# Rescheduling of the SSD chunk pipeline and of the attention head pipeline, with the weight low-part subtraction moved to one engine

A Trainium2 kernel in Tile, reviewed for correctness before it was run.

## The reference

~~~python
import math
import jax, jax.numpy as jnp
from jax import lax
import numpy as np
D_MODEL = 1024
BATCH = 1
SEQ = 512
DEPTH = 1
ATTN_HEADS = 8
ATTN_HEAD_DIM = 64
ATTN_V_DIM = 2 * ATTN_HEAD_DIM
Q_BLOCK = 128
NUM_BUCKETS = 32
MAX_DISTANCE = 128
SSM_EXPAND = 2
SSM_D_INNER = SSM_EXPAND * D_MODEL
SSM_HEAD_DIM = 64
SSM_HEADS = SSM_D_INNER // SSM_HEAD_DIM
SSM_GROUPS = 4
SSM_HEADS_PER_GROUP = SSM_HEADS // SSM_GROUPS
SSM_STATE = 128
SSM_CONV = 4
SSM_CHUNK = 128
D_FF = 2816
FFN_CONV = 3
RMS_EPS = 1e-6
SUBLN_EPS = 1e-5
Q_COLS = ATTN_HEADS * 2 * ATTN_HEAD_DIM
K_COLS = ATTN_HEADS * 2 * ATTN_HEAD_DIM
V_COLS = ATTN_HEADS * ATTN_V_DIM
Z_COLS = SSM_D_INNER
BC_COLS = SSM_GROUPS * SSM_STATE
XBC_COLS = SSM_D_INNER + 2 * BC_COLS
DT_COLS = SSM_HEADS
GATE_COLS = 2 * D_MODEL
IN_COLS = Q_COLS + K_COLS + V_COLS + Z_COLS + XBC_COLS + DT_COLS + GATE_COLS
kernel_name = "hybrid_diffattn_mamba2_gated_convffn"
def rms_norm(x, g, eps=RMS_EPS):
    xf = x.astype(jnp.float32)
    y = xf * lax.rsqrt(jnp.mean(xf * xf, axis=-1, keepdims=True) + eps)
    return (y * g.astype(jnp.float32)).astype(x.dtype)
def causal_dwconv(x, w, b):
    k = w.shape[0]
    y = lax.conv_general_dilated(
        x, w[:, None, :].astype(x.dtype), window_strides=(1,), padding=[(k - 1, 0)],
        dimension_numbers=('NWC', 'WIO', 'NWC'), feature_group_count=x.shape[-1])
    return y + b.astype(x.dtype)
def t5_causal_bucket(qpos, kpos):
    n = jnp.maximum(qpos[:, None] - kpos[None, :], 0)
    max_exact = NUM_BUCKETS // 2
    nf = jnp.maximum(n, 1).astype(jnp.float32)
    large = max_exact + (jnp.log(nf / max_exact) / math.log(MAX_DISTANCE / max_exact)
                         * (NUM_BUCKETS - max_exact)).astype(jnp.int32)
    large = jnp.minimum(large, NUM_BUCKETS - 1)
    return jnp.where(n < max_exact, n, large)
def diff_attention(q, k, v, lam, rel_bias):
    b, h, _, s, _ = q.shape
    n_blocks = s // Q_BLOCK
    kpos = jnp.arange(s, dtype=jnp.int32)
    def one_block(i):
        start = i * Q_BLOCK
        qb = lax.dynamic_slice_in_dim(q, start, Q_BLOCK, axis=3)
        qpos = start + jnp.arange(Q_BLOCK, dtype=jnp.int32)
        bias = jnp.take(rel_bias, t5_causal_bucket(qpos, kpos), axis=0)
        bias = jnp.transpose(bias.astype(jnp.float32), (2, 0, 1))
        logits = jnp.einsum('bhmqd,bhmkd->bhmqk', qb, k).astype(jnp.float32)
        logits = logits + bias[None, :, None]
        logits = jnp.where((qpos[:, None] >= kpos[None, :])[None, None, None], logits, -jnp.inf)
        p = jax.nn.softmax(logits, axis=-1)
        a = p[:, :, 0] - lam * p[:, :, 1]
        return jnp.einsum('bhqk,bhkv->bhqv', a.astype(v.dtype), v)
    out = lax.map(one_block, jnp.arange(n_blocks, dtype=jnp.int32))
    return jnp.transpose(out, (1, 2, 0, 3, 4)).reshape(b, h, s, v.shape[-1])
def ssd_chunked_scan(x, dt, a, bmat, cmat):
    b, s = x.shape[:2]
    nc = s // SSM_CHUNK
    g, k, p, n = SSM_GROUPS, SSM_HEADS_PER_GROUP, SSM_HEAD_DIM, SSM_STATE
    def to_chunks(t):
        return jnp.swapaxes(t.reshape((b, nc, SSM_CHUNK) + t.shape[2:]), 0, 1)
    xs = to_chunks((x * dt[..., None]).reshape(b, s, g, k, p))
    adts = to_chunks((dt * a).reshape(b, s, g, k))
    bs, cs = to_chunks(bmat), to_chunks(cmat)
    causal = jnp.tril(jnp.ones((SSM_CHUNK, SSM_CHUNK), dtype=bool))[None, :, :, None, None]
    def step(state, inp):
        xc, ac, bc, cc = inp
        cum = jnp.cumsum(ac, axis=1)
        seg = cum[:, :, None] - cum[:, None, :]
        decay = jnp.exp(jnp.where(causal, seg, -jnp.inf))
        cb = jnp.einsum('blgn,bsgn->blsg', cc, bc)
        y_diag = jnp.einsum('blsgk,bsgkp->blgkp', cb[..., None] * decay, xc)
        y_off = jnp.einsum('blgn,bgkpn->blgkp', cc, state) * jnp.exp(cum)[..., None]
        total = cum[:, -1]
        w = jnp.exp(total[:, None] - cum)
        new_state = state * jnp.exp(total)[..., None, None] + jnp.einsum(
            'bsgn,bsgkp->bgkpn', bc, xc * w[..., None])
        return new_state, y_diag + y_off
    init = jnp.zeros((b, g, k, p, n), dtype=jnp.float32)
    _, ys = lax.scan(step, init, (xs, adts, bs, cs))
    return jnp.swapaxes(ys, 0, 1).reshape(b, s, SSM_HEADS, p)
def setup_inputs(seed: int = 0) -> dict:
    key = jax.random.key(seed)
    ks = jax.random.split(key, 32)
    f32 = jnp.float32
    nrm = lambda k, shape, scale: jax.random.normal(k, shape, f32) * scale
    gain = lambda k, shape: 1.0 + 0.02 * jax.random.normal(k, shape, f32)
    L = DEPTH
    dt0 = jnp.exp(jax.random.uniform(ks[10], (L, SSM_HEADS), f32, math.log(1e-3), math.log(1e-1)))
    return {
        "x": nrm(ks[0], (BATCH, SEQ, D_MODEL), 1.0),
        "rel_bias": nrm(ks[1], (NUM_BUCKETS, ATTN_HEADS), 0.5),
        "norm_mix_g": gain(ks[2], (L, D_MODEL)),
        "w_in": nrm(ks[3], (L, D_MODEL, IN_COLS), D_MODEL ** -0.5),
        "q_norm_g": gain(ks[4], (L, ATTN_HEAD_DIM)),
        "k_norm_g": gain(ks[5], (L, ATTN_HEAD_DIM)),
        "lambda_q1": nrm(ks[6], (L, ATTN_HEAD_DIM), 0.1),
        "lambda_k1": nrm(ks[7], (L, ATTN_HEAD_DIM), 0.1),
        "lambda_q2": nrm(ks[8], (L, ATTN_HEAD_DIM), 0.1),
        "lambda_k2": nrm(ks[9], (L, ATTN_HEAD_DIM), 0.1),
        "attn_subln_g": gain(ks[11], (L, ATTN_V_DIM)),
        "conv_ssm_w": nrm(ks[12], (L, SSM_CONV, XBC_COLS), SSM_CONV ** -0.5),
        "conv_ssm_b": nrm(ks[13], (L, XBC_COLS), 0.02),
        "dt_bias": dt0 + jnp.log(-jnp.expm1(-dt0)),
        "a_log": jnp.log(jax.random.uniform(ks[14], (L, SSM_HEADS), f32, 1.0, 16.0)),
        "d_skip": gain(ks[15], (L, SSM_HEADS)),
        "ssm_norm_g": gain(ks[16], (L, SSM_D_INNER)),
        "w_proj_attn": nrm(ks[17], (L, V_COLS, D_MODEL), V_COLS ** -0.5),
        "w_proj_ssm": nrm(ks[18], (L, SSM_D_INNER, D_MODEL), SSM_D_INNER ** -0.5),
        "w_out": nrm(ks[19], (L, D_MODEL, D_MODEL), D_MODEL ** -0.5),
        "norm_ffn_g": gain(ks[20], (L, D_MODEL)),
        "w_up": nrm(ks[21], (L, D_MODEL, 2 * D_FF), D_MODEL ** -0.5),
        "conv_ffn_w": nrm(ks[22], (L, FFN_CONV, 2 * D_FF), FFN_CONV ** -0.5),
        "conv_ffn_b": nrm(ks[23], (L, 2 * D_FF), 0.02),
        "w_down": nrm(ks[24], (L, D_FF, D_MODEL), D_FF ** -0.5),
    }
def reference(x, rel_bias, norm_mix_g, w_in, q_norm_g, k_norm_g, lambda_q1, lambda_k1,
              lambda_q2, lambda_k2, attn_subln_g, conv_ssm_w, conv_ssm_b, dt_bias, a_log,
              d_skip, ssm_norm_g, w_proj_attn, w_proj_ssm, w_out, norm_ffn_g, w_up,
              conv_ffn_w, conv_ffn_b, w_down):
    b, s, _ = x.shape
    f32 = jnp.float32
    sizes = [Q_COLS, K_COLS, V_COLS, Z_COLS, XBC_COLS, DT_COLS]
    offsets = list(np.cumsum(sizes))
    for l in range(DEPTH):
        h = rms_norm(x, norm_mix_g[l])
        proj = h @ w_in[l]
        q, k, v, z, xbc, dt_raw, gate_logits = jnp.split(proj, offsets, axis=-1)
        scale = ATTN_HEAD_DIM ** -0.5
        q = rms_norm(q.reshape(b, s, ATTN_HEADS, 2, ATTN_HEAD_DIM), q_norm_g[l]) * scale
        k = rms_norm(k.reshape(b, s, ATTN_HEADS, 2, ATTN_HEAD_DIM), k_norm_g[l])
        q = jnp.transpose(q, (0, 2, 3, 1, 4))
        k = jnp.transpose(k, (0, 2, 3, 1, 4))
        v = jnp.transpose(v.reshape(b, s, ATTN_HEADS, ATTN_V_DIM), (0, 2, 1, 3))
        lam_init = 0.8 - 0.6 * math.exp(-0.3 * l)
        lam = (jnp.exp(jnp.sum(lambda_q1[l].astype(f32) * lambda_k1[l].astype(f32)))
               - jnp.exp(jnp.sum(lambda_q2[l].astype(f32) * lambda_k2[l].astype(f32)))
               + lam_init)
        o = diff_attention(q, k, v, lam, rel_bias)
        o = rms_norm(o, attn_subln_g[l], SUBLN_EPS) * (1.0 - lam_init)
        y_attn = jnp.transpose(o, (0, 2, 1, 3)).reshape(b, s, V_COLS)
        xbc = jax.nn.silu(causal_dwconv(xbc, conv_ssm_w[l], conv_ssm_b[l]))
        xs, bm, cm = jnp.split(xbc, [SSM_D_INNER, SSM_D_INNER + BC_COLS], axis=-1)
        xs = xs.reshape(b, s, SSM_HEADS, SSM_HEAD_DIM).astype(f32)
        dt = jax.nn.softplus(dt_raw.astype(f32) + dt_bias[l].astype(f32))
        a = -jnp.exp(a_log[l].astype(f32))
        y = ssd_chunked_scan(xs, dt, a,
                             bm.reshape(b, s, SSM_GROUPS, SSM_STATE).astype(f32),
                             cm.reshape(b, s, SSM_GROUPS, SSM_STATE).astype(f32))
        y = y + xs * d_skip[l].astype(f32)[:, None]
        y = y.reshape(b, s, SSM_D_INNER) * jax.nn.silu(z.astype(f32))
        y = rms_norm(y.reshape(b, s, SSM_GROUPS, SSM_D_INNER // SSM_GROUPS),
                     ssm_norm_g[l].reshape(SSM_GROUPS, SSM_D_INNER // SSM_GROUPS), SUBLN_EPS)
        y_ssm = y.reshape(b, s, SSM_D_INNER).astype(x.dtype)
        gates = jax.nn.sigmoid(gate_logits.astype(f32))
        g_attn, g_ssm = gates[..., :D_MODEL], gates[..., D_MODEL:]
        mixed = (g_attn * (y_attn @ w_proj_attn[l]).astype(f32)
                 + g_ssm * (y_ssm @ w_proj_ssm[l]).astype(f32)).astype(x.dtype)
        x = x + mixed @ w_out[l]
        h = rms_norm(x, norm_ffn_g[l])
        u = causal_dwconv(h @ w_up[l], conv_ffn_w[l], conv_ffn_b[l])
        u_gate, u_val = u[..., :D_FF], u[..., D_FF:]
        x = x + (jax.nn.silu(u_gate) * u_val) @ w_down[l]
    return x
_drawn_inputs = setup_inputs
def setup_inputs(seed=0):
    import zlib
    import numpy as np
    out = dict(_drawn_inputs(seed))
    spreads = {}
    factors = {'norm_mix_g': 2.708,
     'q_norm_g': 7.862,
     'k_norm_g': 6.774,
     'lambda_q1': 5.441,
     'lambda_k2': 8.0,
     'attn_subln_g': 6.644,
     'conv_ssm_b': 4.019,
     'd_skip': 8.0,
     'ssm_norm_g': 5.947,
     'norm_ffn_g': 4.552,
     'conv_ffn_b': 4.538}
    for name, (base, spread) in spreads.items():
        noise = np.random.default_rng([zlib.crc32(name.encode()), seed]).standard_normal(out[name].shape)
        drawn = base * np.exp(spread * noise) if base else spread * noise
        out[name] = __import__('jax').numpy.asarray(drawn.astype(out[name].dtype))
    for name, factor in factors.items():
        out[name] = (out[name] * factor).astype(out[name].dtype)
    return out
~~~

## The kernel before

This version passed the check below.

Parts that the change does not touch are left out, as marked.

~~~python
import math
from contextlib import ExitStack
import numpy as np
import concourse.bass as bass
import concourse.tile as tile
from concourse import mybir
from concourse._compat import with_exitstack
F32 = mybir.dt.float32
F32R = mybir.dt.float32r
I32 = mybir.dt.int32
AF = mybir.ActivationFunctionType
ALU = mybir.AluOpType
AX = mybir.AxisListType
PSUM = bass.MemoryType.PSUM
DRAM = bass.MemoryType.DRAM
P = 128
S = 512
D = 1024
NK = 8
NCH = 4
NG = 4
HPG = 8
NH = 8
DFF_T = 22
NEG = -1.0e30
LAM_INIT = 0.8 - 0.6 * math.exp(-0.3 * 0)
C_G1 = 0
C_CW = C_G1 + 8
C_CB = C_CW + 96
C_G2 = C_CB + 24
C_FW = C_G2 + 8
C_FB = C_FW + 132
C_SG = C_FB + 44
C_QG = C_SG + 1
C_KG = C_QG + 1
C_DK = C_KG + 1
C_NG = C_DK + 16
C_N = C_NG + 16
def _units():
    def of(g, names):
        return [(n, g) for n in names.split()]
    o = of(0, "B C x0 z0 x1 z1 x2 z2 x3 z3") + of(1, "B C x0 z0 x1 z1 x2 z2 x3 z3")
    for g in (2, 3):
        o += [(n, g - 2 if n[0] == "p" else g) for n in "B z0 C z1 p0 x0 p1 x1 p2 x2 x3 p3 z2 z3".split()]
    o += [(n, 2 if n[0] == "p" else 3) for n in "e0 e1 e2 p0 e3 p1 e4 p2 e5 p3 e6 e7".split()]
    return o + of(3, "p0 p1 p2 p3")
SSD_UNITS = _units()
SSD_AT = [(11, (12, 14, 16, 18), (12, 15, 17, 19), 21, 23),
          (22, (23, 25, 28, 31), (23, 26, 29, 32), 34, 36),
          (35, (36, 38, 41, 44), (36, 39, 42, 45), 47, 49),
          (47, (48, 50, 52, 54), (48, 51, 53, 55), 57, 58)]
class Weights:
    def __init__(self, tc, ctx, ws, ahead):
        self.nc, self.tc, self.ws, self.ahead = tc.nc, tc, ws, ahead
        self.raw = ctx.enter_context(tc.tile_pool(name="wraw", bufs=3))
        self.parts = ctx.enter_context(tc.tile_pool(name="wparts", bufs=4))
        self.at = 0
        self.ready = []
        self.pool_units = frozenset(range(71, 91))
    def load(self, ahead=None):
        nc = self.nc
        with self.tc.high_priority(offset=ahead or self.ahead):
            raw = self.raw.tile([P, 1024], F32, name="wr")
            nc.sync.dma_start(out=raw, in_=self.ws[self.at])
            hi = self.parts.tile([P, 1024], F32R, name="wh")
            nc.scalar.copy(out=hi, in_=raw)
            lo = self.parts.tile([P, 1024], F32R, name="wl")
            eng = nc.gpsimd if self.at in self.pool_units else nc.vector
            eng.tensor_sub(out=lo, in0=raw, in1=hi.bitcast(F32))
        self.at += 1
        self.ready.append((hi, lo))
    def next(self):
        if not self.ready:
            self.load()
        return self.ready.pop(0)
@with_exitstack
def block_kernel(ctx, tc, xt, ws, cols, heads, lams, relb, ident_d, ut_d, onehot_d, mline_d, out):
    nc = tc.nc
    V, A, G, T = nc.vector, nc.scalar, nc.gpsimd, nc.tensor
    const = ctx.enter_context(tc.tile_pool(name="const", bufs=1))
    small = ctx.enter_context(tc.tile_pool(name="small", bufs=4))
    dram = ctx.enter_context(tc.tile_pool(name="scratch", bufs=1, space=DRAM))
    mm = ctx.enter_context(tc.tile_pool(name="mm", bufs=3, space=PSUM))
    tpp = ctx.enter_context(tc.tile_pool(name="tpp", bufs=2, space=PSUM))
    sm_ctx = ExitStack()
    sm = sm_ctx.enter_context(tc.tile_pool(name="sm", bufs=3, space=PSUM, reuse_waits="tile"))
    def cst(name, shape, src, pool=None):
        t = (pool or const).tile(shape, F32, name=name)
        nc.sync.dma_start(out=t, in_=src)
        return t
    def rsqrt(v, out_t, n, scale=None):
        it = small.tile([P, 32], I32, name="rsi", bufs=2)[:, :n]
        y = small.tile([P, 32], F32, name="rsy", bufs=2)[:, :n]
        t = small.tile([P, 32], F32, name="rst", bufs=4)[:, :n]
        V.tensor_scalar(out=it, in0=v.bitcast(I32), scalar1=1, scalar2=None, op0=ALU.logical_shift_right)
        V.tensor_scalar(out=y.bitcast(I32), in0=it, scalar1=-1, scalar2=0x5F3759DF, op0=ALU.mult, op1=ALU.add)
        for step in range(3):
            V.scalar_tensor_tensor(out=t, in0=y, scalar=-0.5, in1=y, op0=ALU.mult, op1=ALU.mult)
            V.tensor_mul(out=t, in0=t, in1=v)
            V.scalar_tensor_tensor(out=out_t if step == 2 else y, in0=t, scalar=1.5, in1=y, op0=ALU.add, op1=ALU.mult)
    ident = const.tile([P, P], F32, name="ident")
    ones = const.tile([P, P], F32, name="ones")
    fixed = ctx.enter_context(tc.tile_pool(name="fixed", bufs=1, side="right", reuse_waits="tile"))
    pc = fixed.tile([P, C_N], F32, name="pc")
    W = Weights(tc, ctx, ws, 600)
    xg_ctx = ExitStack()
    xg_pool = xg_ctx.enter_context(tc.tile_pool(name="xg", bufs=1))
    xH = [xg_pool.tile([P, S], F32R, name=f"xH{k}") for k in range(NK)]
    xL = [xg_pool.tile([P, S], F32R, name=f"xL{k}") for k in range(NK)]
    V.memset(ones, 1.0)
    def row_scale(sqs, n, col, bc, pool, alt):
        ps = [(alt if t < 2 else tpp).tile([P, S], F32, name="sm" if t < 2 else "tp") for t in range(4)]
        for k, sq in enumerate(sqs):
            for t in range(4):
                T.matmul(ps[t][:, 0:1], lhsT=sq(t), rhs=ones[:, 0:1], start=(k == 0), stop=(k == n - 1))
        v = small.tile([P, 4], F32, name="rsv")
# ... lines 117 to 119 left out
        pb = tpp.tile([P, S], F32, name="tp")
        dg = pool.tile([P, 4, P], F32, name="diag")
# ... lines 122 to 125 left out
    r_col = fixed.tile([P, 4], F32, name="r_col")
    r_bc = const.tile([P, S], F32, name="r_bc")
    mid_ctx = ExitStack()
    with tc.tile_pool(name="x0", bufs=1, side="right", reuse_waits="tile") as x0:
        with tc.high_priority(offset=100000):
            nc.sync.dma_start(out=pc, in_=cols)
            xa = [x0.tile([P, 2, S], F32, name=f"x{k}") for k in range(NK // 2)]
            for k in range(NK // 2):
                nc.sync.dma_start(out=xa[k], in_=xt[:, 2 * k:2 * k + 2])
                if k == 1:
                    W.load(100000)
            nc.sync.dma_start(out=ident, in_=ident_d)
            def squares():
                for k in range(NK):
# ... lines 140 to 144 left out
                for k in range(NK):
                    xk = xa[k // 2][:, k % 2]
                    sq = x0.tile([P, S], F32, name="sq", bufs=4)
                    if k % 4 == 3:
                        G.tensor_mul(out=sq, in0=xk, in1=xk)
                    else:
                        A.activation(out=sq, in_=xk, func=AF.Square)
                    if k == 0:
                        tot = sq
                    else:
                        V.tensor_add(out=tot, in0=tot, in1=sq)
                yield lambda t: tot[:, t * P:(t + 1) * P]
# ... lines 157 to 161 left out
    def ctile(get, n, rH, rL):
        ps = mm.tile([P, S], F32, name="mm")
# ... lines 164 to 173 left out
    qcol = const.tile([P, 3, NCH, 32], F32, name="qcol")
    etot = const.tile([P, 32, NCH], F32, name="etot")
    cum_d = dram.tile([NG, NCH, HPG, P], F32, name="cum_d")
    ecum_d = dram.tile([32, S], F32, name="ecum_d")
    line_d = dram.tile([NH, 384], F32, name="line_d")
    ps_dt = in_ctile()
    with tc.tile_pool(name="dtp", bufs=1, side="right", reuse_waits="tile") as dp:
        def rt(name):
            return dp.tile([32, S], F32, name=name)
        nega = dp.tile([32, 1], F32, name="nega")
# ... lines 184 to 195 left out
        V.tensor_scalar(out=adt, in0=dtr, scalar1=nega[:, 0:1], scalar2=-1.0, op0=ALU.mult, op1=ALU.mult)
        for c in range(NCH):
            sl = slice(c * P, (c + 1) * P)
            V.tensor_tensor_scan(out=cum[:, sl], data0=ones[0:32, :], data1=adt[:, sl], initial=0.0,
                                 op0=ALU.mult, op1=ALU.add)
        for g in range(NG):
            nc.sync.dma_start(out=cum_d[g].rearrange("c h l -> h c l"),
                              in_=cum[g * HPG:(g + 1) * HPG, :].rearrange("h (c l) -> h c l", c=NCH))
        A.activation(out=ecum, in_=cum, func=AF.Exp)
        nc.sync.dma_start(out=ecum_d, in_=ecum)
        for c in range(NCH):
            sl = slice(c * P, (c + 1) * P)
            A.activation(out=wrow[:, sl], in_=cum[:, sl], func=AF.Exp, scale=-1.0, bias=cum[:, c * P + P - 1:c * P + P])
        nc.sync.dma_start(out=etot, in_=ecum_d.rearrange("h (c l) -> h c l", c=NCH)[:, :, P - 1].partition_broadcast(P))
        pq = sm.tile([P, S], F32, name="sm")
        for i, src in enumerate((cum, wrow, dtr)):
            for c in range(NCH):
                o = (i * NCH + c) * 32
                T.transpose(out=pq[:, o:o + 32], in_=src[:, c * P:(c + 1) * P], identity=ident[0:32, 0:32])
        A.copy(out=qcol.rearrange("p a c h -> p (a c h)"), in_=pq[:, 0:384])
    accp = mid_ctx.enter_context(tc.tile_pool(name="accp", bufs=1, side="right", reuse_waits="tile"))
    acc = [accp.tile([P, S], F32, name=f"acc{c}") for c in range(8)]
    nlam = fixed.tile([P, 16], F32, name="nlam")[:, 0:1]
    gqk = const.tile([P, 1], F32, name="gqk")
    def att_consts(bp):
        rb = bp.tile([32, 2 * NH], F32, name="xc", bufs=3)
        nc.sync.dma_start(out=rb[:, :NH], in_=relb)
        nc.sync.dma_start(out=rb[:, NH:], in_=relb[31].partition_broadcast(32))
        oh = bp.tile([32, 384], F32, name="xtok", bufs=8)
        nc.sync.dma_start(out=oh, in_=onehot_d)
        ml = bp.tile([NH, 384], F32, name="xtok", bufs=8)
        nc.sync.dma_start(out=ml, in_=mline_d)
        V.tensor_sub(out=rb[:, :NH], in0=rb[:, :NH], in1=rb[:, NH:])
        lm = bp.tile([P, 4, 64], F32, name="xtok", bufs=8)
        nc.sync.dma_start(out=lm, in_=lams.partition_broadcast(P))
        lp = bp.tile([P, 2, 64], F32, name="xtok", bufs=8)
        V.tensor_mul(out=lp, in0=lm[:, 0::2, :], in1=lm[:, 1::2, :])
        ls = small.tile([P, 2], F32, name="ls", bufs=1)
# ... lines 234 to 239 left out
        def line():
            pl = sm.tile([P, S], F32, name="sm")
            T.matmul(pl[0:NH, 0:384], lhsT=rb[:, :NH], rhs=oh, start=True, stop=True)
            V.tensor_add(out=ml, in0=ml, in1=pl[0:NH, 0:384])
            nc.sync.dma_start(out=line_d, in_=ml)
        return line
    ssd_ctx = ExitStack()
    sp = ssd_ctx.enter_context(tc.tile_pool(name="ssd", bufs=2, side="right", reuse_waits="tile"))
    groups = [{} for _ in range(NG)]
    at = {}
    def conv_tile(ct, dst):
        ps = in_ctile()
        raw = sp.tile([P, S + 3], F32, name="raw")
        G.memset(raw[:, 0:3], 0.0)
        V.tensor_mul(out=raw[:, 3:], in0=ps, in1=r_bc)
        w = [hw[:, ct * 4 + j:ct * 4 + j + 1] for j in range(4)]
        A.activation(out=dst, in_=raw[:, 3:], func=AF.Identity, scale=w[3], bias=hw[:, 96 + ct:97 + ct])
        for j in (2, 1, 0):
            V.scalar_tensor_tensor(out=dst, in0=raw[:, j:j + S], scalar=w[j], in1=dst, op0=ALU.mult, op1=ALU.add)
        A.activation(out=raw[:, 0:S], in_=dst, func=AF.Tanh)
        V.scalar_tensor_tensor(out=dst, in0=raw[:, 0:S], scalar=1.0, in1=dst, op0=ALU.add, op1=ALU.mult)
    def flip(src):
        tp = mm.tile([P, S], F32, name="mm")
        for c in range(NCH):
            T.transpose(out=tp[:, c * P:(c + 1) * P], in_=src[:, c * P:(c + 1) * P], identity=ident)
        return tp
    def tokens_b(st):
        tp = flip(st["B"])
        st["Bt"] = sp.tile([P, NCH, P], F32, name="Bt")
        A.copy(out=st["Bt"].rearrange("p c n -> p (c n)"), in_=tp)
    def tokens_x(g, j, xc):
        tp = flip(xc)
        for c in range(NCH):
            for m in range(2):
                h = g * HPG + 2 * j + m
                A.activation(out=groups[g]["x"][c][:, (2 * j + m) * 64:(2 * j + m + 1) * 64],
                             in_=tp[:, c * P + m * 64:c * P + (m + 1) * 64], func=AF.Copy, scale=qcol[:, 2, c, h:h + 1])
    def unit(n, name, g):
        kind, j = name[0], int(name[1]) if len(name) > 1 else 0
        st = groups[g]
        if kind == "B":
            st["B"] = sp.tile([P, S], F32, name="Bc")
            conv_tile(16 + g, st["B"])
            at.setdefault(n + (2 if n else 4), []).append(lambda: tokens_b(st))
        elif kind == "C":
            st["C"] = sp.tile([P, S], F32, name="Cc")
            conv_tile(20 + g, st["C"])
        elif kind == "x":
            if j == 0:
                st["x"] = [sp.tile([P, S], F32, name="xtok", bufs=8) for _ in range(NCH)]
                st["Y"] = sp.tile([P, 4, S], F32, name="Y")
            xc = sp.tile([P, S], F32, name="xc", bufs=3)
            conv_tile(4 * g + j, xc)
            A.activation(out=st["Y"][:, j], in_=xc, func=AF.Copy, scale=pc[:, C_DK + 4 * g + j:C_DK + 4 * g + j + 1])
            at.setdefault(n + (3 if n < 4 else 2), []).append(lambda: tokens_x(g, j, xc))
        elif kind == "z":
            if j == 0:
                st["z"] = sp.tile([P, 4, S], F32, name="sz")
# ... lines 298 to 300 left out
            zt = sp.tile([P, S], F32, name="raw")
            A.activation(out=zt, in_=zs, func=AF.Tanh)
            V.scalar_tensor_tensor(out=zs, in0=zt, scalar=1.0, in1=zs, op0=ALU.add, op1=ALU.mult)
        elif kind == "e":
            if j % 4 == 0:
                gates.append(sp.tile([P, 4, S], F32, name="Y" if j else "sz"))
            ps = in_ctile()
            gt = gates[-1][:, j % 4]
            V.tensor_mul(out=gt, in0=ps, in1=r_bc)
            A.activation(out=gt, in_=gt, func=AF.Tanh, scale=0.5)
        else:
            h, l = W.next()
            for i in range(2):
                c = 2 * j + i
                ps = ctile(lambda k: (h[:, (i * 4 + k) * P:(i * 4 + k + 1) * P], l[:, (i * 4 + k) * P:(i * 4 + k + 1) * P]),
                           4, lambda k: st["yH"][:, k, :], lambda k: st["yL"][:, k, :])
                if g == 0:
                    A.copy(out=acc[c], in_=ps)
                else:
                    V.tensor_add(out=acc[c], in0=acc[c], in1=ps)
                if g == NG - 1:
                    V.scalar_tensor_tensor(out=acc[c], in0=gates[c // 4][:, c % 4], scalar=1.0, in1=acc[c],
                                           op0=ALU.add, op1=ALU.mult)
    gates = []
    h3 = lambda t: t.rearrange("p (h d) -> p h d", h=HPG)
    j4 = lambda t: t.rearrange("p (j l) -> p j l", j=4)
    def chunk_pre(g, c):
        st = groups[g]
        cs = slice(c * P, (c + 1) * P)
        dec = sp.tile([P, HPG, P], F32, name="dec", bufs=3)
        nc.sync.dma_start(out=dec, in_=cum_d[g, c].partition_broadcast(P))
        for h in range(HPG):
            A.activation(out=dec[:, h], in_=dec[:, h], func=AF.Relu, scale=-1.0,
                         bias=qcol[:, 0, c, g * HPG + h:g * HPG + h + 1])
        A.activation(out=dec, in_=dec, func=AF.Exp, scale=-1.0)
        pcb = sm.tile([P, S], F32, name="sm")[:, :P]
        T.matmul(pcb, lhsT=st["B"][:, cs], rhs=st["C"][:, cs], start=True, stop=True)
        cb = sp.tile([P, P], F32, name="cb")
        V.tensor_mul(out=cb, in0=pcb, in1=ut)
        V.tensor_mul(out=dec, in0=dec, in1=cb.unsqueeze(1).to_broadcast([P, HPG, P]))
        st["dec", c] = dec
        if c < NCH - 1:
            xw = st["xw", c] = sp.tile([P, S], F32, name="xw")
            G.tensor_mul(out=h3(xw), in0=h3(st["x"][c]),
                         in1=qcol[:, 1, c, g * HPG:(g + 1) * HPG].unsqueeze(2).to_broadcast([P, HPG, 64]))
        if c > 0:
            ec = st["ec", c] = sp.tile([P, 4, P], F32, name="ec")
            for m in range(2):
                nc.sync.dma_start(out=ec[m * 64:(m + 1) * 64], in_=bass.AP(
                    tensor=ecum_d.tensor, offset=ecum_d.offset + (g * HPG + m) * S + c * P,
                    ap=[[0, 64], [2 * S, 4], [1, P]]))
    def chunk_state(g, c):
        st = groups[g]
        cs = slice(c * P, (c + 1) * P)
        if c > 0:
            state = st["state"]
            yo = sm.tile([P, S], F32, name="sm")
            for j in range(4):
                T.matmul(yo[:, j * P:(j + 1) * P], lhsT=state[:, j * P:(j + 1) * P], rhs=st["C"][:, cs],
                         start=True, stop=True)
            t2 = sp.tile([P, 4, P], F32, name="t2")
            V.tensor_mul(out=t2, in0=j4(yo), in1=st["ec", c])
            G.tensor_add(out=st["Y"][:, :, cs], in0=st["Y"][:, :, cs], in1=t2)
        if c < NCH - 1:
            pst = sm.tile([P, S], F32, name="sm")
            T.matmul(pst, lhsT=st["Bt"][:, c], rhs=st["xw", c], start=True, stop=True)
            ns = sp.tile([P, S], F32, name="state")
            if c == 0:
                A.copy(out=ns, in_=pst)
            else:
                G.tensor_mul(out=h3(ns), in0=h3(state),
                             in1=etot[:, g * HPG:(g + 1) * HPG, c:c + 1].to_broadcast([P, HPG, 64]))
                V.tensor_add(out=ns, in0=ns, in1=pst)
            st["state"] = ns
    def chunk_out(g, c):
        st = groups[g]
        cs = slice(c * P, (c + 1) * P)
        Y, dec, xk = st["Y"], st["dec", c], st["x"][c]
        yd = sm.tile([P, S], F32, name="sm")
        for h in range(HPG):
            T.matmul(yd[(h % 2) * 64:(h % 2) * 64 + 64, (h // 2) * P:(h // 2 + 1) * P],
                     lhsT=xk[:, h * 64:(h + 1) * 64], rhs=dec[:, h], start=True, stop=True)
        V.tensor_add(out=Y[:, :, cs], in0=Y[:, :, cs], in1=j4(yd))
        G.tensor_mul(out=Y[:, :, cs], in0=Y[:, :, cs], in1=st["z"][:, :, cs])
        sq = sp.tile([P, 4, P], F32, name="t2")
        A.activation(out=sq, in_=Y[:, :, cs], func=AF.Square)
        V.tensor_add(out=sq[:, 0:2], in0=sq[:, 0:2], in1=sq[:, 2:4])
        sm4 = st["sq", c] = sp.tile([P, P], F32, name="sq4")
        V.tensor_add(out=sm4, in0=sq[:, 0], in1=sq[:, 1])
    def chunk_stat(g, c):
        st = groups[g]
        if c == 0:
            st["stat"] = tpp.tile([P, S], F32, name="tp")
        T.matmul(st["stat"][:, c:c + 1], lhsT=st["sq", c], rhs=ones[:, 0:1], start=True, stop=True)
        if c == NCH - 1:
            v = small.tile([P, 4], F32, name="ssv", bufs=2)
            V.tensor_scalar(out=v, in0=st["stat"][:, 0:4], scalar1=1.0 / S, scalar2=1e-5, op0=ALU.mult, op1=ALU.add)
            rs = small.tile([P, 4], F32, name="ssr", bufs=2)
            rsqrt(v, rs, 4)
            dg = st["dg"] = sp.tile([P, 4, P], F32, name="t2")
            for t in range(4):
                A.activation(out=dg[:, t], in_=ident, func=AF.Copy, scale=rs[:, t:t + 1])
    def group_norm(g):
        st = groups[g]
        Y = st["Y"]
        st["yH"] = sp.tile([P, 4, S], F32R, name="yH", bufs=1)
        st["yL"] = sp.tile([P, 4, S], F32R, name="yL", bufs=1)
        pb = tpp.tile([P, S], F32, name="tp")
        for t in range(4):
            T.matmul(pb[:, t * P:(t + 1) * P], lhsT=ones, rhs=st["dg"][:, t], start=True, stop=True)
        for j in range(4):
            V.scalar_tensor_tensor(out=Y[:, j], in0=Y[:, j], scalar=pc[:, C_NG + 4 * g + j:C_NG + 4 * g + j + 1], in1=pb,
                                   op0=ALU.mult, op1=ALU.mult)
            A.copy(out=st["yH"][:, j], in_=Y[:, j])
            V.tensor_sub(out=st["yL"][:, j], in0=Y[:, j], in1=st["yH"][:, j].bitcast(F32))
    for g, (first, states, outs, last, norm) in enumerate(SSD_AT):
        def put(n, f, *a):
            at.setdefault(n, []).append(lambda: f(*a))
        put(first, chunk_pre, g, 0)
        for c in range(NCH):
            put(states[c], chunk_state, g, c)
            if c > 0:
                put(outs[c], chunk_stat, g, c - 1)
            put(outs[c], chunk_out, g, c)
            if c + 1 < NCH:
                put(outs[c], chunk_pre, g, c + 1)
        put(last, chunk_stat, g, NCH - 1)
        put(norm, group_norm, g)
    for n, (name, g) in enumerate(SSD_UNITS):
        unit(n, name, g)
        for f in at.pop(n, []):
            f()
        if n == 47:
            bias_line = att_consts(sp)
        elif n == 51:
            bias_line()
    assert not at
    ssd_ctx.close()
    ya_pool = mid_ctx.enter_context(tc.tile_pool(name="ya", bufs=1, side="right", reuse_waits="tile"))
    yaH = [ya_pool.tile([P, S], F32R, name=f"yaH{h}") for h in range(NH)]
    yaL = [ya_pool.tile([P, S], F32R, name=f"yaL{h}") for h in range(NH)]
    gp = mid_ctx.enter_context(tc.tile_pool(name="gt", bufs=1, side="right", reuse_waits="tile"))
    gts = [gp.tile([P, S], F32, name=f"gt{c}") for c in range(8)]
    att_ctx = ExitStack()
    ap = att_ctx.enter_context(tc.tile_pool(name="att", bufs=2, side="right", reuse_waits="tile"))
    pairs = [{} for _ in range(4)]
    heads_ = [{} for _ in range(NH)]
    def block_pieces(done):
        u, hold = [], {}
        def piece(t, half):
            if not u:
                u.extend(W.next() for _ in range(2))
            if half == 0:
                hold["ps"] = mm.tile([P, S], F32, name="mm")[:, :256]
# ... lines 455 to 464 left out
    def gate_pieces(c):
        hold = {}
        def piece(i):
            if i == 0:
                hold["w"], hold["ps"] = W.next(), mm.tile([P, S], F32, name="mm")
# ... lines 470 to 479 left out
    def pair_pieces(p_):
        st = pairs[p_]
        def done(i, t, ps):
            if i == 0 and t == 0:
                st["ss"] = small.tile([P, 32], F32, name="qkss", bufs=2)
            if t == 0:
                st["qk"[i]] = ap.tile([P, 4, 4, 64], F32, name="qk", bufs=4)
            ss, raw = st["ss"], st["qk"[i]]
            A.copy(out=raw[:, t].rearrange("p a d -> p (a d)"), in_=ps)
            sq = ap.tile([P, 4, 64], F32, name="qksq", bufs=1)
            A.activation(out=sq.rearrange("p a d -> p (a d)"), in_=ps, func=AF.Square, scale=r_col[:, t:t + 1])
            V.tensor_reduce(out=ss[:, i * 16 + t * 4:i * 16 + (t + 1) * 4], in_=sq, axis=AX.X, op=ALU.add)
            if i == 1 and t == 3:
                v = small.tile([P, 32], F32, name="qkv", bufs=2)
                V.tensor_scalar(out=v, in0=ss, scalar1=1.0 / 64, scalar2=1e-6, op0=ALU.mult, op1=ALU.add)
                rr = small.tile([P, 32], F32, name="qkr", bufs=2)
                rsqrt(v, rr, 32)
                for j, nm in enumerate("qk"):
                    r1 = rr[:, j * 16:(j + 1) * 16]
                    V.tensor_mul(out=r1.rearrange("p (t a) -> p t a", t=4), in0=r1.rearrange("p (t a) -> p t a", t=4),
# ... lines 500 to 502 left out
        def vdone(t, ps):
            if t == 0:
                st["v"] = ap.tile([P, 4, 256], F32, name="vt")
# ... lines 506 to 508 left out
    qlow = [[ap.tile([P, S], F32R, name=f"ql{i}{m}", bufs=1) for m in range(2)] for i in range(2)]
# ... lines 510 to 513 left out
    def prep(h):
        st, hh, H = pairs[h // 2], h % 2, heads_[h]
        tps = []
        for nm in ("q", "k"):
            tp = tpp.tile([P, S], F32, name="tp")
# ... lines 519 to 524 left out
        for m in range(2):
            a, b = slice(m * 64, m * 64 + 64), slice(64 - m * 64, 128 - m * 64)
            q2 = ap.tile([P, S], F32R, name=f"qq{m}")
# ... lines 528 to 531 left out
        for m in range(2):
            a, b = slice(m * 64, m * 64 + 64), slice(64 - m * 64, 128 - m * 64)
            k2 = ap.tile([P, S], F32R, name=f"ks{m}")
# ... lines 535 to 538 left out
        b0 = ap.tile([P, 256], F32, name="b0", bufs=1)
        nc.sync.dma_start(out=b0, in_=bass.AP(tensor=line_d.tensor, offset=line_d.offset + 384 * h, ap=[[1, P], [1, 256]]))
        H["bias"] = ap.tile([P, 256], F32, name="bias")
        G.tensor_copy(out=H["bias"], in_=bass.AP(tensor=b0.tensor, offset=b0.offset + 255, ap=[list(b0.ap[0]), [-1, 256]]))
        H["r"] = small.tile([P, 4, 2], F32, name="es", bufs=3)
    def logits(h, i):
# ... lines 545 to 548 left out
        nm, ss = small.tile([P, 2], F32, name="nm", bufs=8), small.tile([P, 2], F32, name="sums", bufs=5)
        if i < 2:
            lg = lgp.tile([P, S], F32, name="lg")
            lgs = [lg[:, m * n:(m + 1) * n] for m in range(2)]
        else:
            lgs = [lgp.tile([P, S], F32, name="lg")[:, :n] for _ in range(2)]
# ... lines 555 to 565 left out
        for m in range(2):
            p_ = ap.tile([P, S], F32, name="p", bufs=6)[:, :n]
            A.activation(out=p_, in_=lgs[m], func=AF.Exp, bias=nm[:, m:m + 1], accum_out=ss[:, m:m + 1])
            pr.append(p_)
        V.reciprocal(out=H["r"][:, i], in_=ss)
        cf = small.tile([P, 1], F32, name="cf", bufs=3)
# ... lines 572 to 574 left out
    def flip_a(h, i):
        H, n = heads_[h], (i + 1) * P
        tp = tpp.tile([P, S], F32, name="tp")
        for b in range(i + 1):
            T.transpose(out=tp[:, b * P:(b + 1) * P], in_=H["a", i][:, b * P:(b + 1) * P], identity=ident)
        aT = H["aT", i] = ap.tile([P, S], F32, name="aT")
        A.copy(out=aT[:, :n], in_=tp[:, :n])
    def values(h, i):
        H, hh, vt = heads_[h], h % 2, pairs[h // 2]["v"]
        if i == 0:
            H["po"] = pop.tile([P, S], F32, name="po")
# ... lines 586 to 591 left out
        o = H["o"] = ap.tile([P, 4, P], F32, name="o")
        sq = ap.tile([P, P], F32, name="qksq", bufs=1)
        v = small.tile([P, 4], F32, name="ov", bufs=3)
# ... lines 595 to 598 left out
        rr = small.tile([P, 4], F32, name="orr", bufs=2)
# ... lines 600 to 602 left out
    def head_out(h):
        tp = tpp.tile([P, S], F32, name="tp")
# ... lines 605 to 611 left out
    def pa_pieces(c):
        hold = {}
        def piece(i):
            if i == 0:
                hold["w"], hold["ps"] = W.next(), mm.tile([P, S], F32, name="mm")
                pas.append((hold["w"], hold["ps"]))
            (h, l), ps = hold["w"], hold["ps"]
            for k in range(2 * i, min(2 * i + 2, NH - 1)):
                hk, lk = h[:, k * P:(k + 1) * P], l[:, k * P:(k + 1) * P]
                T.matmul(ps, lhsT=hk, rhs=yaH[k], start=(k == 0), stop=False)
                T.matmul(ps, lhsT=hk, rhs=yaL[k], start=False, stop=False)
                T.matmul(ps, lhsT=lk, rhs=yaH[k], start=False, stop=False)
        return [lambda i=i: piece(i) for i in range(4)]
    sm_ctx.close()
    ps_ctx = ExitStack()
    lgp = ps_ctx.enter_context(tc.tile_pool(name="lgp", bufs=2, space=PSUM, reuse_waits="tile"))
    pop = ps_ctx.enter_context(tc.tile_pool(name="pop", bufs=1, space=PSUM, reuse_waits="tile"))
    pieces, start, todo = pair_pieces(0), [], {}
    for p_ in range(4):
        start.append(len(pieces))
        if p_ < 3:
            pieces += pair_pieces(p_ + 1) + gate_pieces(p_)
        else:
            for c in range(3, 8):
                pieces += gate_pieces(c)
            pa = [pa_pieces(c) for c in range(3)]
            pieces += [f for q in pa for f in q[:3]] + [q[3] for q in pa]
    def put(n, f, *a):
        todo.setdefault(n, []).append(lambda: f(*a))
    put(start[0] - 3, prep, 0)
    for p_ in range(4):
        for e, (prep_at, ats) in enumerate(zip((5, 22), ((0, 3, 7, 10), (14, 17, 21, 24)) if p_ < 3 else ((0, 3, 6, 9), (12, 15, 18, 21)))):
            h = 2 * p_ + e
            if h < NH - 1:
                put(start[p_] + prep_at, prep, h + 1)
            for i, n in enumerate(ats):
                n += start[p_]
                lag = 7 if p_ < 3 else 6
                put(n, logits, h, i)
                put(n + lag, flip_a, h, i)
                put(n + lag + 2, values, h, i)
            put(ats[3] + start[p_] + lag + 7, head_out, h)
    for n, f in enumerate(pieces):
        f()
        for g in todo.pop(n, []):
            g()
    for n in sorted(todo):
        for g in todo[n]:
            g()
    ps_ctx.close()
    att_ctx.close()
    mix_ctx = ExitStack()
    mp = mix_ctx.enter_context(tc.tile_pool(name="mixp", bufs=1, reuse_waits="tile"))
    mH = [mp.tile([P, S], F32R, name=f"mH{c}") for c in range(8)]
    mL = [mp.tile([P, S], F32R, name=f"mL{c}") for c in range(8)]
    for c in range(8):
        (h, l), pa = pas[c] if c < 3 else (W.next(), mm.tile([P, S], F32, name="mm"))
        for k in range(NH - 1 if c < 3 else 0, NH):
            hk, lk = h[:, k * P:(k + 1) * P], l[:, k * P:(k + 1) * P]
            T.matmul(pa, lhsT=hk, rhs=yaH[k], start=(k == 0), stop=False)
            T.matmul(pa, lhsT=hk, rhs=yaL[k], start=False, stop=False)
            T.matmul(pa, lhsT=lk, rhs=yaH[k], start=False, stop=(k == NH - 1))
        m = gts[c]
        V.scalar_tensor_tensor(out=m, in0=m, scalar=1.0, in1=pa, op0=ALU.add, op1=ALU.mult)
        V.tensor_add(out=m, in0=m, in1=acc[c])
        A.activation(out=mH[c], in_=m, func=AF.Copy, scale=0.5)
# ... lines 678 to 680 left out
    x1p = ctx.enter_context(tc.tile_pool(name="x1p", bufs=1, side="right", reuse_waits="tile"))
    x1 = [x1p.tile([P, S], F32, name=f"x1{c}") for c in range(8)]
    hH = [x1p.tile([P, S], F32R, name=f"hH{c}") for c in range(8)]
    hL = [x1p.tile([P, S], F32R, name=f"hL{c}") for c in range(8)]
    r2_col = const.tile([P, 4], F32, name="r2_col")
    r2_bc = r_bc
    with tc.tile_pool(name="rsp", bufs=2, space=PSUM, reuse_waits="tile") as rsp, tc.tile_pool(name="wo", bufs=2, side="right", reuse_waits="tile") as op:
        ssq = op.tile([P, S], F32, name="ssq2", bufs=1)
        def squares():
            for c in range(8):
# ... lines 691 to 693 left out
                xk = op.tile([P, S], F32, name="xr")
                nc.sync.dma_start(out=xk, in_=xt[:, c])
                V.tensor_add(out=x1[c], in0=xk, in1=ps)
                g2 = pc[:, C_G2 + c:C_G2 + c + 1]
# ... lines 698 to 700 left out
                sq = op.tile([P, S], F32, name="sq2", bufs=3)
                A.activation(out=sq, in_=x1[c], func=AF.Square)
                if c > 0:
                    G.tensor_add(out=ssq, in0=prev, in1=sq)
                prev = ssq if c > 0 else sq
            yield lambda t: ssq[:, t * P:(t + 1) * P]
        row_scale(squares(), 1, r2_col, r2_bc, op, rsp)
    mix_ctx.close()
    xg_ctx.close()
    fp = ctx.enter_context(tc.tile_pool(name="ffa", bufs=1, reuse_waits="tile"))
    aH = [fp.tile([P, S], F32R, name=f"aH{i}") for i in range(DFF_T)]
    aL = [fp.tile([P, S], F32R, name=f"aL{i}") for i in range(DFF_T)]
    ft = ctx.enter_context(tc.tile_pool(name="fft", bufs=2, side="right", reuse_waits="tile"))
    def up_tile(ct, dst):
        h, l = W.next()
        ps = ctile(lambda k: (h[:, k * P:(k + 1) * P], l[:, k * P:(k + 1) * P]), NK, lambda k: hH[k], lambda k: hL[k])
        raw = ft.tile([P, S + 2], F32, name="uraw")
        G.memset(raw[:, 0:2], 0.0)
        V.tensor_mul(out=raw[:, 2:], in0=ps, in1=r2_bc)
        w = [pc[:, C_FW + ct * 3 + j:C_FW + ct * 3 + j + 1] for j in range(3)]
        A.activation(out=dst, in_=raw[:, 2:], func=AF.Identity, scale=w[2], bias=pc[:, C_FB + ct:C_FB + ct + 1])
        for j in (1, 0):
            V.scalar_tensor_tensor(out=dst, in0=raw[:, j:j + S], scalar=w[j], in1=dst, op0=ALU.mult, op1=ALU.add)
    for i in range(DFF_T):
        ug = ft.tile([P, S], F32, name="ug")
        up_tile(i, ug)
        A.activation(out=ug, in_=ug, func=AF.Silu)
        uv = ft.tile([P, S], F32, name="uv")
# ... lines 729 to 733 left out
    for c in range(8):
# ... lines 735 to 740 left out
        V.tensor_add(out=x1[c], in0=x1[c], in1=ps)
        nc.sync.dma_start(out=out[c], in_=x1[c])
def _buckets():
    n = np.arange(-127, 257)
# ... lines 745 to 747 left out
    onehot = ((np.arange(32)[:, None] == b[None, :]) & (n >= 0)[None, :]).astype(np.float32)
    mline = np.broadcast_to(np.where(n < 0, NEG, 0.0).astype(np.float32), (NH, 384))
    return onehot, np.ascontiguousarray(mline)
def kernel(x, rel_bias, norm_mix_g, w_in, q_norm_g, k_norm_g, lambda_q1, lambda_k1, lambda_q2, lambda_k2,
# ... lines 752 to 767 left out
         w_up, conv_ffn_w, conv_ffn_b, w_down))
    q_, k_, v_ = (tok(w_in[:, i * 1024:(i + 1) * 1024]) for i in range(3))
    z_ = chan(w_in[:, 3072:5120])
    xbc = chan(w_in[:, 5120:8192])
    wdt = np.zeros((D, P), np.float32)
    wdt[:, :32] = w_in[:, 8192:8224]
    gate = chan(w_in[:, 8224:])
    pa, wo, up = chan(w_proj_attn), chan(w_out), chan(w_up)
    pssm = w_proj_ssm.reshape(4, 4, P, 4, 2, P).transpose(0, 3, 2, 4, 1, 5).reshape(4, 4, P, 1024)
    dn = ctiles(w_down).transpose(0, 2, 1, 3).reshape(22, 8, P, P).transpose(0, 2, 1, 3).reshape(22, P, 1024)
    def unit(name, g):
        kind, j = name[0], int(name[1]) if len(name) > 1 else 0
        src, i = {"B": (xbc, 16 + g), "C": (xbc, 20 + g), "x": (xbc, 4 * g + j), "z": (z_, 4 * g + j),
                  "e": (gate, 8 + j), "p": (pssm[g], j)}[kind]
        return src[i:i + 1]
    order = [chan(wdt)] + [unit(*u) for u in SSD_UNITS]
    for p_ in range(4):
        order += [q_[2 * p_:2 * p_ + 2], k_[2 * p_:2 * p_ + 2], v_[2 * p_:2 * p_ + 2]]
        if p_ > 0:
            order.append(gate[p_ - 1:p_])
    order += [gate[3:8], pa]
    order.append(wo)
    for i in range(DFF_T):
        order += [up[i:i + 1], up[DFF_T + i:DFF_T + i + 1]]
    order.append(dn)
    ws = np.concatenate(order)
    def colsof(v):
        return v.reshape(-1, P).T
    cols = np.concatenate([
        colsof(norm_mix_g),
        conv_ssm_w.T.reshape(24, P, 4).transpose(1, 0, 2).reshape(P, 96), colsof(conv_ssm_b),
        colsof(norm_ffn_g),
        conv_ffn_w.T.reshape(44, P, 3).transpose(1, 0, 2).reshape(P, 132), colsof(conv_ffn_b),
        colsof(attn_subln_g), colsof(np.tile(q_norm_g, 2)), colsof(np.tile(k_norm_g, 2)),
        colsof(np.repeat(d_skip, 64)), colsof(ssm_norm_g)], axis=1)
    onehot, mline = _buckets()
    arrays = {
        "in_xt": x.T.reshape(NK, P, S).transpose(1, 0, 2),
        "in_ws": ws,
# ... lines 807 to 817 left out
    args = [nc.dram_tensor(n, a.shape, mybir.dt.from_np(a.dtype), kind="ExternalInput").ap() for n, a in arrays.items()]
    args.append(nc.dram_tensor("out_y", (8, P, S), F32, kind="ExternalOutput").ap())
# ... lines 820 to 825 left out
~~~

## The change

The change splits each SSD chunk's preparation into three steps. `chunk_load` issues the broadcast DMAs early, `chunk_pre` builds the decay matrix, and `chunk_in` scales the tokens for the state update, so DMA latency and ScalarE work hide behind earlier projection units. A new `SSD_AT` table places these steps and merges the state and output slots of each chunk.

In attention, one list of `steps` drives logits, transpose and value products at fixed lags across all heads. Gate 2 moves into the last pair's filler work, and the host weight order follows. All weight low parts are now computed on VectorE.

~~~diff
--- before.py
+++ after.py
@@ -44,30 +44,28 @@
         o += [(n, g - 2 if n[0] == "p" else g) for n in "B z0 C z1 p0 x0 p1 x1 p2 x2 x3 p3 z2 z3".split()]
     o += [(n, 2 if n[0] == "p" else 3) for n in "e0 e1 e2 p0 e3 p1 e4 p2 e5 p3 e6 e7".split()]
     return o + of(3, "p0 p1 p2 p3")
 SSD_UNITS = _units()
-SSD_AT = [(11, (12, 14, 16, 18), (12, 15, 17, 19), 21, 23),
-          (22, (23, 25, 28, 31), (23, 26, 29, 32), 34, 36),
-          (35, (36, 38, 41, 44), (36, 39, 42, 45), 47, 49),
-          (47, (48, 50, 52, 54), (48, 51, 53, 55), 57, 58)]
+SSD_AT = [(8, 10, (12, 14, 16, 19), 21, 22),
+          (19, 20, (22, 25, 29, 32), 34, 36),
+          (32, 33, (35, 38, 41, 45), 47, 49),
+          (45, 46, (48, 50, 52, 54), 56, 58)]
 class Weights:
     def __init__(self, tc, ctx, ws, ahead):
         self.nc, self.tc, self.ws, self.ahead = tc.nc, tc, ws, ahead
         self.raw = ctx.enter_context(tc.tile_pool(name="wraw", bufs=3))
         self.parts = ctx.enter_context(tc.tile_pool(name="wparts", bufs=4))
         self.at = 0
         self.ready = []
-        self.pool_units = frozenset(range(71, 91))
     def load(self, ahead=None):
         nc = self.nc
         with self.tc.high_priority(offset=ahead or self.ahead):
             raw = self.raw.tile([P, 1024], F32, name="wr")
             nc.sync.dma_start(out=raw, in_=self.ws[self.at])
             hi = self.parts.tile([P, 1024], F32R, name="wh")
             nc.scalar.copy(out=hi, in_=raw)
             lo = self.parts.tile([P, 1024], F32R, name="wl")
-            eng = nc.gpsimd if self.at in self.pool_units else nc.vector
-            eng.tensor_sub(out=lo, in0=raw, in1=hi.bitcast(F32))
+            nc.vector.tensor_sub(out=lo, in0=raw, in1=hi.bitcast(F32))
         self.at += 1
         self.ready.append((hi, lo))
     def next(self):
         if not self.ready:
@@ -323,13 +321,22 @@
                                            op0=ALU.add, op1=ALU.mult)
     gates = []
     h3 = lambda t: t.rearrange("p (h d) -> p h d", h=HPG)
     j4 = lambda t: t.rearrange("p (j l) -> p j l", j=4)
+    def chunk_load(g, c):
+        st = groups[g]
+        dec = st["dec", c] = sp.tile([P, HPG, P], F32, name="dec", bufs=3)
+        nc.sync.dma_start(out=dec, in_=cum_d[g, c].partition_broadcast(P))
+        if c > 0:
+            ec = st["ec", c] = sp.tile([P, 4, P], F32, name="ec")
+            for m in range(2):
+                nc.sync.dma_start(out=ec[m * 64:(m + 1) * 64], in_=bass.AP(
+                    tensor=ecum_d.tensor, offset=ecum_d.offset + (g * HPG + m) * S + c * P,
+                    ap=[[0, 64], [2 * S, 4], [1, P]]))
     def chunk_pre(g, c):
         st = groups[g]
         cs = slice(c * P, (c + 1) * P)
-        dec = sp.tile([P, HPG, P], F32, name="dec", bufs=3)
-        nc.sync.dma_start(out=dec, in_=cum_d[g, c].partition_broadcast(P))
+        dec = st["dec", c]
         for h in range(HPG):
             A.activation(out=dec[:, h], in_=dec[:, h], func=AF.Relu, scale=-1.0,
                          bias=qcol[:, 0, c, g * HPG + h:g * HPG + h + 1])
         A.activation(out=dec, in_=dec, func=AF.Exp, scale=-1.0)
@@ -337,19 +344,14 @@
         T.matmul(pcb, lhsT=st["B"][:, cs], rhs=st["C"][:, cs], start=True, stop=True)
         cb = sp.tile([P, P], F32, name="cb")
         V.tensor_mul(out=cb, in0=pcb, in1=ut)
         V.tensor_mul(out=dec, in0=dec, in1=cb.unsqueeze(1).to_broadcast([P, HPG, P]))
-        st["dec", c] = dec
+    def chunk_in(g, c):
+        st = groups[g]
         if c < NCH - 1:
             xw = st["xw", c] = sp.tile([P, S], F32, name="xw")
             G.tensor_mul(out=h3(xw), in0=h3(st["x"][c]),
                          in1=qcol[:, 1, c, g * HPG:(g + 1) * HPG].unsqueeze(2).to_broadcast([P, HPG, 64]))
-        if c > 0:
-            ec = st["ec", c] = sp.tile([P, 4, P], F32, name="ec")
-            for m in range(2):
-                nc.sync.dma_start(out=ec[m * 64:(m + 1) * 64], in_=bass.AP(
-                    tensor=ecum_d.tensor, offset=ecum_d.offset + (g * HPG + m) * S + c * P,
-                    ap=[[0, 64], [2 * S, 4], [1, P]]))
     def chunk_state(g, c):
         st = groups[g]
         cs = slice(c * P, (c + 1) * P)
         if c > 0:
@@ -412,19 +414,25 @@
             V.scalar_tensor_tensor(out=Y[:, j], in0=Y[:, j], scalar=pc[:, C_NG + 4 * g + j:C_NG + 4 * g + j + 1], in1=pb,
                                    op0=ALU.mult, op1=ALU.mult)
             A.copy(out=st["yH"][:, j], in_=Y[:, j])
             V.tensor_sub(out=st["yL"][:, j], in0=Y[:, j], in1=st["yH"][:, j].bitcast(F32))
-    for g, (first, states, outs, last, norm) in enumerate(SSD_AT):
+    for g, (dec0, xw0, chunks, last, norm) in enumerate(SSD_AT):
         def put(n, f, *a):
             at.setdefault(n, []).append(lambda: f(*a))
-        put(first, chunk_pre, g, 0)
-        for c in range(NCH):
-            put(states[c], chunk_state, g, c)
+        put(dec0 - 1, chunk_load, g, 0)
+        put(dec0, chunk_pre, g, 0)
+        put(xw0, chunk_load, g, 1)
+        put(xw0, chunk_in, g, 0)
+        for c, n in enumerate(chunks):
             if c > 0:
-                put(outs[c], chunk_stat, g, c - 1)
-            put(outs[c], chunk_out, g, c)
+                put(n, chunk_stat, g, c - 1)
+            put(n, chunk_state, g, c)
+            put(n, chunk_out, g, c)
+            if c + 2 < NCH:
+                put(n, chunk_load, g, c + 2)
             if c + 1 < NCH:
-                put(outs[c], chunk_pre, g, c + 1)
+                put(n, chunk_pre, g, c + 1)
+                put(n, chunk_in, g, c + 1)
         put(last, chunk_stat, g, NCH - 1)
         put(norm, group_norm, g)
     for n, (name, g) in enumerate(SSD_UNITS):
         unit(n, name, g)
@@ -629,29 +637,29 @@
     pieces, start, todo = pair_pieces(0), [], {}
     for p_ in range(4):
         start.append(len(pieces))
         if p_ < 3:
-            pieces += pair_pieces(p_ + 1) + gate_pieces(p_)
+            pieces += pair_pieces(p_ + 1) + (gate_pieces(p_) if p_ < 2 else [])
         else:
-            for c in range(3, 8):
+            for c in range(2, 8):
                 pieces += gate_pieces(c)
             pa = [pa_pieces(c) for c in range(3)]
             pieces += [f for q in pa for f in q[:3]] + [q[3] for q in pa]
     def put(n, f, *a):
         todo.setdefault(n, []).append(lambda: f(*a))
-    put(start[0] - 3, prep, 0)
+    steps = []
     for p_ in range(4):
-        for e, (prep_at, ats) in enumerate(zip((5, 22), ((0, 3, 7, 10), (14, 17, 21, 24)) if p_ < 3 else ((0, 3, 6, 9), (12, 15, 18, 21)))):
-            h = 2 * p_ + e
-            if h < NH - 1:
-                put(start[p_] + prep_at, prep, h + 1)
-            for i, n in enumerate(ats):
-                n += start[p_]
-                lag = 7 if p_ < 3 else 6
-                put(n, logits, h, i)
-                put(n + lag, flip_a, h, i)
-                put(n + lag + 2, values, h, i)
-            put(ats[3] + start[p_] + lag + 7, head_out, h)
+        steps += [start[p_] + n for n in ((0, 3, 7, 10, 14, 17, 21, 24) if p_ < 2 else range(0, 24, 3))]
+    steps += [steps[-1] + n for n in (3, 6, 9, 12, 15)]
+    for h in range(NH):
+        first = steps[4 * h] if h else start[0] + 1
+        put(first - 6 if h % 2 else first - 5, prep, h)
+    for n in range(4 * NH + 5):
+        for f, back in ((logits, 0), (flip_a, 2), (values, 3)):
+            if 0 <= n - back < 4 * NH:
+                put(steps[n], f, (n - back) // 4, (n - back) % 4)
+        if n >= 8 and n % 4 == 0:
+            put(steps[n], head_out, n // 4 - 2)
     for n, f in enumerate(pieces):
         f()
         for g in todo.pop(n, []):
             g()
@@ -782,11 +790,11 @@
         return src[i:i + 1]
     order = [chan(wdt)] + [unit(*u) for u in SSD_UNITS]
     for p_ in range(4):
         order += [q_[2 * p_:2 * p_ + 2], k_[2 * p_:2 * p_ + 2], v_[2 * p_:2 * p_ + 2]]
-        if p_ > 0:
+        if 0 < p_ < 3:
             order.append(gate[p_ - 1:p_])
-    order += [gate[3:8], pa]
+    order += [gate[2:8], pa]
     order.append(wo)
     for i in range(DFF_T):
         order += [up[i:i + 1], up[DFF_T + i:DFF_T + i + 1]]
     order.append(dn)
~~~

## The check

The check is the build for the chip, then a run in the instruction-level simulator with its race detector on. The run must end, and the outputs must be finite and agree with the reference within bounds. The ways it can end:

A. it passes
B. a data race: two accesses to the same memory (SBUF, PSUM or DRAM) that nothing orders, a PSUM bank conflict among them
C. a semaphore race: a wait that different increments can meet, or an increment or clear that is not ordered with a wait and can change what the wait sees
D. deadlock or hang: instructions wait on each other for ever, whether the build finds the cycle, the simulator stops, or the run times out
E. NaN or inf turns up in an output or on the way
F. wrong values: finite, but they differ from the reference by more than the check allows
G. a read of memory that was never written or still holds another tile's data, or an access out of bounds
H. the build refuses the kernel: no space, an operand or instruction that the hardware rules do not allow, or a check of the builder such as low-precision accumulation
I. the chip stops the program with an error

## The review, before the run

**Tokens against `chunk_in` (least trust).** `chunk_in(g, 0)` reads all 512 columns of `st["x"][0]`. Those columns are written in four pieces by `tokens_x(g, j, xc)`, where j = 3 covers columns 384 to 511.

- Unit `x3` queues its piece with `at.setdefault(n + (3 if n < 4 else 2), [])`. Group 0's units are B0 C1 x0=2 z0=3 x1=4 z1=5 x2=6 z2=7 x3=8 z3=9, so j = 3 runs at step 10.
- The new table gives group 0 `xw0 = 10`, and `put(xw0, chunk_in, g, 0)` uses the same key.
- The `put` loop over `SSD_AT` finishes before the unit loop starts, while `tokens_x` is appended during unit 8. `at[10]` is therefore `chunk_load(0,1)`, `chunk_in(0,0)`, `tokens_x(0,3)`.
- `for f in at.pop(n, [])` runs them in that order, so the GpSimd multiply into `xw` is traced before columns 384 to 511 of `x[0]` are written.
- Tile then sees a write after a read and holds the write behind the read. No reordering can repair it.

The same collision occurs in group 1 (x3=18, tokens at 20, `xw0 = 20`) and group 3 (x3=44, tokens at 46, `xw0 = 46`). Group 2 is safe: x3=30, tokens at 32, `xw0 = 33`.

The old table started at 11, 22, 35 and 47, always after the tokens at 10, 20, 32 and 46.

In groups 0 and 1 the `xtok` slots are on their first use, so the bytes are unwritten or left from an earlier pool. In group 3 the slots last held group 1's tokens. Either way the read is illegal. If it were let through, NaN or stale data would flow through `xw` into `pst` and the state.

**Other SSD orders, safe.**
- `chunk_pre(g,0)` at 8, 19, 32, 45 follows both B and C of its group.
- `tokens_b` at 4, 12, 22, 36 precedes the first `chunk_state` at 12, 22, 35, 48.
- The z units finish at 9, 19, 33, 47, before the first `chunk_out`.
- Norms at 22, 36, 49, 58 precede the p units at 24, 38, 51, 60, and the single `yH`/`yL` buffer is free each time.

**SSD slots, safe.**
- `dec` (3): `chunk_load(g,c+2)` follows `chunk_out(g,c)`, so at most three are live. The next group's first load at 18, 31, 44 fits.
- `ec` (2): the load for c = 3 follows `chunk_state(g,1)`.
- `xtok` (8): group 2's tiles start at 27, after group 0's last use at 19. The constants at 47 follow group 2's last use at 45.
- `Y`, `sz`, `Bc`, `Cc`, `Bt`: each reuse two groups later follows the last reader.
- `t2` (2): `dg` plus one square tile overlap at 35 and 48, which is exactly two.
- `tpp` (2): `stat` plus one `pb` at most.

**Attention, safe.** The old 28-piece period implies 24 pieces per pair and 4 per gate. Starts are 24, 52, 80, 104, and the pa pieces run from 128 to 139.
- `steps` has 32 + 5 = 37 entries, matching `range(4 * NH + 5)`.
- `prep` runs at 20, 32, 47, 60, 75, 86, 99, 110, each after its pair's q and k and after the logits of head h-2.
- `aT` (2): at step n, item n-2 is written while n-3 is still to be read, so two are live.
- `p` (6) and `po` (1) also fit.
- `head_out(5)` is at 116, before pa starts. `head_out(6)` is at 128, before the k = 6 pieces at 137. `head_out(7)` at 140 is drained by the leftover loop before the mix.
- Weight order: kernel and host both use gate 0 after pair 1, gate 1 after pair 2, and gates 2 to 7 before pa.

**Engine move.** `lo` on VectorE computes the same subtraction.

The build should find no slot cycle, so the first failure is the early read in the simulator.

A 4%, B 2%, C 1%, D 3%, E 24%, F 5%, G 59%, H 2%, I 0%

Forecast: G

## The result

The version read memory that it had not written, or went out of bounds.

~~~text
RuntimeError: Attempt to read data for sbuf tensor xtok_388 (id: 79) accessed memory that's partially uninitialized
~~~

## The repair

A later version passed the same check. Against the failing version:

~~~diff
--- before.py
+++ after.py
@@ -272,30 +272,30 @@
                 h = g * HPG + 2 * j + m
                 A.activation(out=groups[g]["x"][c][:, (2 * j + m) * 64:(2 * j + m + 1) * 64],
                              in_=tp[:, c * P + m * 64:c * P + (m + 1) * 64], func=AF.Copy, scale=qcol[:, 2, c, h:h + 1])
     def unit(n, name, g):
         kind, j = name[0], int(name[1]) if len(name) > 1 else 0
         st = groups[g]
         if kind == "B":
             st["B"] = sp.tile([P, S], F32, name="Bc")
             conv_tile(16 + g, st["B"])
-            at.setdefault(n + (2 if n else 4), []).append(lambda: tokens_b(st))
+            at.setdefault(n + (2 if n else 4), []).insert(0, lambda: tokens_b(st))
         elif kind == "C":
             st["C"] = sp.tile([P, S], F32, name="Cc")
             conv_tile(20 + g, st["C"])
         elif kind == "x":
             if j == 0:
                 st["x"] = [sp.tile([P, S], F32, name="xtok", bufs=8) for _ in range(NCH)]
                 st["Y"] = sp.tile([P, 4, S], F32, name="Y")
             xc = sp.tile([P, S], F32, name="xc", bufs=3)
             conv_tile(4 * g + j, xc)
             A.activation(out=st["Y"][:, j], in_=xc, func=AF.Copy, scale=pc[:, C_DK + 4 * g + j:C_DK + 4 * g + j + 1])
-            at.setdefault(n + (3 if n < 4 else 2), []).append(lambda: tokens_x(g, j, xc))
+            at.setdefault(n + (3 if n < 4 else 2), []).insert(0, lambda: tokens_x(g, j, xc))
         elif kind == "z":
             if j == 0:
                 st["z"] = sp.tile([P, 4, S], F32, name="sz")
             ps = in_ctile()
             zs = st["z"][:, j]
             V.scalar_tensor_tensor(out=zs, in0=ps, scalar=0.5, in1=r_bc, op0=ALU.mult, op1=ALU.mult)
             zt = sp.tile([P, S], F32, name="raw")
             A.activation(out=zt, in_=zs, func=AF.Tanh)
             V.scalar_tensor_tensor(out=zs, in0=zt, scalar=1.0, in1=zs, op0=ALU.add, op1=ALU.mult)
~~~

## Which parts matter

Each of these was run through the same check:

- only the part of the repair at lines 281 to 281 (from `at.setdefault(n + (2 if n else 4), []).append(lambda: tokens_b(st))`) of the failing version: read memory that it had not written, or went out of bounds, as before
- only the part of the repair at lines 292 to 292 (from `at.setdefault(n + (3 if n < 4 else 2), []).append(lambda: tokens_x(g, `) of the failing version: passed the check

## Why

The fault is an order within one list. The `put` loop over `SSD_AT` fills `at` before any unit runs. Inside `unit`, the line `at.setdefault(n + (3 if n < 4 else 2), []).append(lambda: tokens_x(g, j, xc))` adds the token writes later, during the unit loop, at the end of whatever list already exists for that step. `for f in at.pop(n, []):` then calls the list from front to back.

The units of group 0 are B0 C1 x0=2 z0=3 x1=4 z1=5 x2=6 z2=7 x3=8 z3=9. `tokens_x` for j = 3 is therefore queued at step 8 + 2 = 10. The new table row `(8, 10, (12, 14, 16, 19), 21, 22)` sets `xw0` to 10, so `put(xw0, chunk_in, g, 0)` is already in `at[10]`. The list is `chunk_load(0, 1)`, `chunk_in(0, 0)`, then `tokens_x` for j = 3.

`chunk_in(0, 0)` computes `xw` with `in0=h3(st["x"][c])`, which reads all 512 columns of `x[0]`. The pieces for j = 0, 1 and 2 ran at steps 5, 6 and 8 and wrote columns 0 to 383. Columns 384 to 511 come from j = 3 and were not yet written. Tile takes dependencies from the order in which the code issues accesses, so it holds the late write behind the read. It cannot restore the intended order. This matches "xtok_388 ... partially uninitialized": the tile carries the name `xtok`, and only part of it was missing.

The same collision stands in group 1 (x3 = 18, tokens at 20, `xw0` 20) and group 3 (x3 = 44, tokens at 46, `xw0` 46). Group 2 escapes, with tokens at 32 and `xw0` 33. The old table started each group at 11, 22, 35 and 47, strictly after tokens at 10, 20, 32 and 46, so the append order never mattered.

The repair changes `append` to `insert(0, ...)` for `tokens_x`, which puts the write ahead of `chunk_in` in `at[10]`, `at[20]` and `at[46]`. The read then follows a complete write, so this cures the fault rather than hiding the message. The part runs decide it: the `tokens_x` line alone passed the check, and the `tokens_b` line alone failed as before.

The `tokens_b` line has nothing to do with this fault. It fires at 4, 12, 22 and 36, while the first `chunk_state` of each group comes at 12, 22, 35 and 48. No two token pieces share a step, so `insert(0, ...)` does not reverse any pair of them.

The new attention `steps`, the split of `chunk_pre`, the reordered gate weights and the move of `lo` to `nc.vector` all stayed in the passing version and are cleared for this check. Raising `xw0` to 11, 21 and 47 in the three affected rows should also work, not run.

The message itself does not say which group's tile `xtok_388` is. Group 0 comes first in code order.

## On a chip

By the code the fault would do harm on a chip: the multiply into `xw` is ordered before the write of columns 384 to 511, so heads 6 and 7 of the affected groups would take stale bytes into the chunk-0 state and carry them into later chunks. No page or run shown says that the chip would report it, so wrong numbers are the likely form (not run).

## The review in hindsight

The review forecast G and named the exact cause. The deciding step was to ask when each entry enters `at`: the `put` loop finishes before the unit loop starts, while `tokens_x` is appended during unit 8, so `at[10]` ends with the write that `chunk_in(0,0)` needs.

It worked this out with unit numbers for all four groups, found the collision in 0, 1 and 3, and cleared group 2. It also checked that the old starts at 11, 22, 35 and 47 had kept the steps apart. The part runs confirm that the `tokens_x` line alone decides the outcome.

Its clearing of `tokens_b` by step numbers agrees with the run in which that line alone changed nothing. The slot counts and attention steps it cleared are consistent with the passing version. No real flaw stands out; it left 24% on E, but gave the illegal read as the first failure.

## What to carry to other kernels

When a schedule table is moved earlier, compare each consumer's step with its producer's step, and treat equal steps as an open question to be answered from the order of insertion into that step's list. Entries appended while the loop is being traced are called after the entries queued beforehand in the same list, so a producer queued late can land after its reader. Tile orders conflicting accesses as the code issues them, so it will faithfully keep a read ahead of the write it needed. Check every trip, since here three groups collided and one did not.
